# A change to a kernel

A Trainium2 kernel in Tile. Each change is traced through the code before it is run; then its result is given, and at the end why.

## The inputs

From the reference program:

~~~python
D_MODEL = 1024
BATCH = 1
SEQ = 256
DEPTH = 1
DEC_BATCH = 1
DEC_SEQ = 1024
PAST_LEN = 128
RET_HEADS = 4
RET_DK = 256
RET_DV = 256
RET_QK_W = RET_HEADS * RET_DK
RET_V_W = RET_HEADS * RET_DV
RET_CHUNK = 128
ROPE_BASE = 10000.0
POOL_WINDOWS = (2, 4, 8, 16)
POOL_GROUPS = 4
POOL_GW = 256
POOL_W = POOL_GROUPS * POOL_GW
MEM_TOKENS = 256
MEM_HEADS = 4
MEM_HD = 256
MEM_W = MEM_HEADS * MEM_HD
N_BRANCH = 3
D_FF = 2816
CONV_W = 3
EPS = 1e-6
IN_SPLITS = (RET_QK_W, 2 * RET_QK_W, 2 * RET_QK_W + RET_V_W, 2 * RET_QK_W + 2 * RET_V_W,
             2 * RET_QK_W + 2 * RET_V_W + POOL_W, 2 * RET_QK_W + 2 * RET_V_W + POOL_W + MEM_W)
IN_COLS = 2 * RET_QK_W + 2 * RET_V_W + POOL_W + MEM_W + N_BRANCH * D_MODEL
kernel_name = "hybrid_retention_pool_memory_encoder"
_drawn_inputs = setup_inputs
def setup_inputs(seed: int = 0) -> dict:
    key = jax.random.key(seed)
    ks = jax.random.split(key, 26)
    f32 = jnp.float32
    def nrm(k, shape, scale):
        return jax.random.normal(k, shape, f32) * scale
    def gain(k, shape):
        return 1.0 + 0.05 * jax.random.normal(k, shape, f32)
    decay_base = jnp.log(2.0 ** (5.0 + jnp.arange(RET_HEADS, dtype=f32)) - 1.0)
    L = DEPTH
    return {
        "x_prompt": nrm(ks[0], (BATCH, SEQ, D_MODEL), 1.0),
        "x_sample": nrm(ks[1], (DEC_BATCH, DEC_SEQ, D_MODEL), 1.0),
        "mem_prompt": nrm(ks[2], (BATCH, MEM_TOKENS, D_MODEL), 1.0),
        "mem_sample": nrm(ks[3], (DEC_BATCH, MEM_TOKENS, D_MODEL), 1.0),
        "g_mix_pre": gain(ks[4], (L, D_MODEL)),
        "g_mix_post": gain(ks[5], (L, D_MODEL)),
        "g_mem": gain(ks[6], (L, D_MODEL)),
        "w_in": nrm(ks[7], (L, D_MODEL, IN_COLS), D_MODEL ** -0.5),
        "decay_fwd": decay_base[None, :] + 0.1 * jax.random.normal(ks[8], (L, RET_HEADS), f32),
        "decay_bwd": decay_base[None, :] + 0.1 * jax.random.normal(ks[9], (L, RET_HEADS), f32),
        "ret_gn": gain(ks[10], (L, RET_V_W)),
        "w_ret_out": nrm(ks[11], (L, RET_V_W, D_MODEL), RET_V_W ** -0.5),
        "pool_w": nrm(ks[12], (L, POOL_GROUPS, POOL_GW, POOL_GW), POOL_GW ** -0.5),
        "pool_scale": gain(ks[13], (L, POOL_W)),
        "w_pool_out": nrm(ks[14], (L, POOL_W, D_MODEL), POOL_W ** -0.5),
        "w_mem_kv": nrm(ks[15], (L, D_MODEL, 2 * MEM_W), D_MODEL ** -0.5),
        "w_mem_out": nrm(ks[16], (L, MEM_W, D_MODEL), MEM_W ** -0.5),
        "w_o": nrm(ks[17], (L, D_MODEL, D_MODEL), D_MODEL ** -0.5),
        "g_ffn_pre": gain(ks[18], (L, D_MODEL)),
        "g_ffn_post": gain(ks[19], (L, D_MODEL)),
        "w_up": nrm(ks[20], (L, D_MODEL, 2 * D_FF), D_MODEL ** -0.5),
        "conv_w": nrm(ks[21], (L, CONV_W, 2 * D_FF), CONV_W ** -0.5),
        "conv_b": nrm(ks[22], (L, 2 * D_FF), 0.02),
        "w_down": nrm(ks[23], (L, D_FF, D_MODEL), D_FF ** -0.5),
    }
def setup_inputs(seed=0):
    import zlib
    import numpy as np
    out = dict(_drawn_inputs(seed))
    spreads = {}
    factors = {'g_mem': 8.0, 'conv_b': 3.553, 'ret_gn': 8.0, 'pool_scale': 8.0}
    for name, (base, spread) in spreads.items():
        noise = np.random.default_rng([zlib.crc32(name.encode()), seed]).standard_normal(out[name].shape)
        drawn = base * np.exp(spread * noise) if base else spread * noise
        out[name] = __import__('jax').numpy.asarray(drawn.astype(out[name].dtype))
    for name, factor in factors.items():
        out[name] = (out[name] * factor).astype(out[name].dtype)
    return out
~~~

## The kernel

This version passes the check below. Parts that the changes do not touch are left out, as marked.

~~~python
from contextlib import ExitStack
import concourse.bass as bass
import concourse.tile as tile
from concourse import mybir
from concourse._compat import with_exitstack
from concourse.masks import make_identity
F32 = mybir.dt.float32
F32R = mybir.dt.float32r
I32 = mybir.dt.int32
AF = mybir.ActivationFunctionType
ALU = mybir.AluOpType
AX = mybir.AxisListType
PSUM = bass.MemoryType.PSUM
DRAM = bass.MemoryType.DRAM
P = 128
D = 1024
TP = 256
TS = 1024
T = TP + TS
KC = D // P
NT = T // P
H = 4
HD = 256
MEM = 256
TM = 2 * MEM
C = 256
NCH = T // C
DFF = 2816
NF = DFF // P
EPS = 1e-6
WINDOWS = (2, 4, 8, 16)
GROUPS = ((0, 512), (512, 512), (1024, 256))
PAD = 16
PW = PAD + TP + PAD + TS + PAD
PCOLS = PW - 2 * PAD
SLOT = 2 * 2 * 642
PK = {}
# ... lines 38 to 42 left out
PK_W = _o
KCN = {}
# ... lines 45 to 49 left out
KC_W = _o
class Weights:
    RAW, RING = 2, 4
    def __init__(self, nc, pool, srcs):
        self.nc, self.pool, self.srcs = nc, pool, srcs
        self.raw, self.hl = {}, {}
        self.n_load = self.n_split = self.n_taken = self.n_done = 0
        self.limit = self.load_limit = len(srcs)
    def load(self):
        if self.n_load < self.load_limit and self.n_load < self.n_split + self.RAW:
            t = self.pool.tile([P, 1024], F32, tag="wr", name="wr", bufs=self.RAW)
            self.nc.sync.dma_start(out=t, in_=self.srcs[self.n_load])
            self.raw[self.n_load] = t
            self.n_load += 1
    def split(self):
        if not self.can_split():
            return
        if self.n_split >= self.n_load:
            self.load()
        h = self.pool.tile([P, 1024], F32R, tag="wh", name="wh", bufs=self.RING)
        l = self.pool.tile([P, 1024], F32R, tag="wl", name="wl", bufs=self.RING)
        self.split_to(h[:], l[:])
        self.hl[self.n_split - 1] = (h, l)
    def split_to(self, h, l):
        r = self.raw.pop(self.n_split)
        self.nc.scalar.activation(h, r[:], AF.Copy)
        self.nc.vector.tensor_tensor(out=l, in0=r[:], in1=h.bitcast(F32), op=ALU.subtract)
        self.n_split += 1
        self.load()
    def tick(self):
        self.load()
        self.split()
    def take(self, n=1):
        self.n_done = self.n_taken
        while self.n_split < self.n_taken + n:
            self.split()
        out = [self.hl.pop(self.n_taken + i) for i in range(n)]
        self.n_taken += n
        while self.n_split < self.n_taken + 2 and self.can_split():
            self.split()
        return out
    def can_split(self):
        return self.n_split < min(self.limit, self.load_limit, self.n_done + self.RING)
@with_exitstack
def encoder(ctx: ExitStack, tc: tile.TileContext, a: dict):
    nc = tc.nc
    const = ctx.enter_context(tc.tile_pool(name="const", bufs=1))
    dram = ctx.enter_context(tc.tile_pool(name="scratch", bufs=1, space=DRAM))
    wpool = ctx.enter_context(tc.tile_pool(name="w", bufs=1))
    big = ctx.enter_context(tc.tile_pool(name="big", bufs=1))
    ctx.enter_context(tc.manual_schedule())
    slots = {"n": 0, "bx": None}
    def slot(shape, dt=F32R):
        n = slots["n"]
        slots["n"] += 1
        pool, tag, bufs = (big, "b", 8) if n % 10 < 8 else (slots["bx"], "bx", 2)
        t = pool.tile([P, SLOT], dt, tag=tag, name=tag, bufs=bufs)
        size = 1
# ... lines 108 to 115 left out
    def hilo(src, hi, lo, scale=None):
        if scale is None:
            nc.scalar.activation(hi, src, AF.Copy)
            nc.vector.tensor_tensor(out=lo, in0=src, in1=hi.bitcast(F32), op=ALU.subtract)
        else:
            nc.scalar.activation(hi, src, AF.Copy, scale=scale)
            nc.vector.scalar_tensor_tensor(out=lo, in0=src, scalar=scale, in1=hi.bitcast(F32),
                                           op0=ALU.mult, op1=ALU.subtract)
    def mm3(out, ah, al, bh, bl, first, last):
        nc.tensor.matmul(out, ah, bh, start=first, stop=False)
        nc.tensor.matmul(out, ah, bl, start=False, stop=False)
        nc.tensor.matmul(out, al, bh, start=False, stop=last)
    def rsqrt(pool, v, n, mul):
        x = pool.tile([P, n], F32, tag=f"rsx{n}", name="rsx")
        y = pool.tile([P, n], F32, tag=f"rsy{n}", name="rsy", bufs=2)
        t = pool.tile([P, n], F32, tag=f"rst{n}", name="rst")
        nc.vector.tensor_scalar(out=x, in0=v, scalar1=mul, scalar2=EPS, op0=ALU.mult, op1=ALU.add)
        nc.vector.tensor_scalar(out=y[:].bitcast(I32), in0=x[:].bitcast(I32), scalar1=1, scalar2=None,
                                op0=ALU.logical_shift_right)
        nc.vector.tensor_scalar(out=y[:].bitcast(I32), in0=y[:].bitcast(I32), scalar1=-1.0,
                                scalar2=float(0x5F3759DF), op0=ALU.mult, op1=ALU.add)
        for _ in range(3):
            nc.vector.tensor_tensor(out=t, in0=y[:], in1=y[:], op=ALU.mult)
            nc.vector.scalar_tensor_tensor(out=t, in0=t[:], scalar=-0.5, in1=x[:], op0=ALU.mult, op1=ALU.mult)
            nc.vector.scalar_tensor_tensor(out=y, in0=t[:], scalar=1.5, in1=y[:], op0=ALU.add, op1=ALU.mult)
        return y
    def rsqrt_act(pool, v):
        s = pool.tile([P, 1], F32, tag="rqs", name="rqs")
        y = pool.tile([P, 1], F32, tag="rqy", name="rqy", bufs=2)
        t = pool.tile([P, 1], F32, tag="rqt", name="rqt")
        nc.scalar.activation(s, v, AF.Sqrt)
        nc.vector.reciprocal(out=y, in_=s[:])
        nc.vector.tensor_tensor(out=t, in0=y[:], in1=y[:], op=ALU.mult)
        nc.vector.scalar_tensor_tensor(out=t, in0=t[:], scalar=-0.5, in1=v, op0=ALU.mult, op1=ALU.mult)
        nc.vector.scalar_tensor_tensor(out=y, in0=t[:], scalar=1.5, in1=y[:], op0=ALU.add, op1=ALU.mult)
        return y
    w_in = a["w_in"]
    srcs = [a["w_kv"][i] for i in range(16)]
    srcs += [w_in[40 + i] for i in range(8)]
    srcs += [w_in[16 + i] for i in range(8)]
    for h in range(H):
        srcs += [w_in[32 + 2 * h], w_in[33 + 2 * h], w_in[2 * h], w_in[2 * h + 1]]
    srcs += [w_in[8 + i] for i in range(8)]
    srcs += [w_in[24 + i] for i in range(8)]
    srcs += [w_in[48 + i] for i in range(24)]
    srcs += [a["w_mem_out"][i] for i in range(8)]
    srcs += [a["w_pool_out"][i] for i in range(8)]
    srcs += [a["w_ret_out"][i] for i in range(8)]
    srcs += [a["w_o"][i] for i in range(8)]
    for _ in range(2):
        for p in range(NF):
            srcs += [a["w_up"][p], a["w_up"][NF + p]]
        srcs += [a["w_down"][i] for i in range(NF)]
    ws = Weights(nc, wpool, srcs)
    wo_at = len(srcs) - 2 * 3 * NF - KC
    ws.limit = wo_at
    ident = const.tile([P, P], F32, name="ident")
    make_identity(nc, ident[:])
    pk = const.tile([P, PK_W], F32, name="pk")
    kc = const.tile([P, KC_W], F32, name="kc")
    def col(name, i=0, n=1):
        o, _ = PK[name]
        return pk[:, o + i:o + i + n]
    def kcol(name):
        o, w = KCN[name]
        return kc[:, o:o + w]
    km_d = [dram.tile([P, 2, TM], F32, name=f"km{h}") for h in range(H)]
    vm_d = [dram.tile([P, 4, HD], F32, name=f"vm{h}") for h in range(H)]
    q_d = [dram.tile([P, NCH, 2, C], F32, name=f"qd{h}") for h in range(H)]
    k_d = [dram.tile([P, NCH, 2, C], F32, name=f"kd{h}") for h in range(H)]
    v_d = [dram.tile([P, NCH, 2, HD], F32, name=f"vd{h}") for h in range(H)]
    g_d = [dram.tile([P, 2, T], F32, name=f"gd{h}") for h in range(H)]
    st_d = [dram.tile([P, 6, 2, HD], F32, name=f"std{h}") for h in range(H)]
    om_d = [dram.tile([P, 2, T], F32, name=f"omd{h}") for h in range(H)]
    yp_d = [dram.tile([P, 2, T], F32, name=f"ypd{h}") for h in range(H)]
    yr_d = [dram.tile([P, 2, T], F32, name=f"yrd{h}") for h in range(H)]
    gate_d = [dram.tile([P, T], F32, name=f"gtd{i}") for i in range(24)]
    x2_d = [dram.tile([P, D], F32, name=f"x2d{i}") for i in range(NT)]
    h2_d = dram.tile([P, KC, T], F32, name="h2d")
    bg = []
    def tick(step=True):
        ws.tick()
        for g in list(bg) if step else ():
            try:
                next(g)
            except StopIteration:
                bg.remove(g)
    def drain():
        while bg:
            tick()
    zs = ExitStack()
    ps_mm = zs.enter_context(tc.tile_pool(name="ps_mm", bufs=4, space=PSUM))
    ps_ch = zs.enter_context(tc.tile_pool(name="ps_ch", bufs=4, space=PSUM))
    ds = ExitStack()
    dec = ds.enter_context(tc.tile_pool(name="dec", bufs=1))
    def bank(pool, shape, tag, name):
        t = pool.tile([P, 512], F32, tag=tag, name=name)
        n = 1
        for s in shape:
            n *= s
        v = t[:, 0:n]
        if len(shape) == 2:
            v = v.rearrange("p (a b) -> p a b", b=shape[1])
        return v
    def mmb(*shape):
        return bank(ps_mm, shape, "mm", "mm")
    def chb(*shape):
        return bank(ps_ch, shape, "ch", "ch")
    p0 = ExitStack()
    s0 = p0.enter_context(tc.tile_pool(name="s0", bufs=1))
    nc.scalar.dma_start(out=pk, in_=a["pk"])
    memT = []
    for c2 in range(4):
        t = s0.tile([P, 2, 2, TM], F32R, name=f"memT{c2}")
        for e in range(2):
            r = s0.tile([P, TM], F32, tag="mtr", name="mtr", bufs=4)
            nc.sync.dma_start(out=r, in_=a["memT"][:, 2 * c2 + e, :])
            if c2 == 0 and e == 0:
                ws.load()
            hilo(r[:], t[:, e, 0, :], t[:, e, 1, :], col("g_mem", 2 * c2 + e))
            memT.append(t[:, e])
        if c2 == 0:
            ws.split()
    mss = s0.tile([P, 4], F32, name="mss")
    mrb = s0.tile([P, TM], F32, name="mrb")
    xss = s0.tile([P, NT], F32, name="xss")
    def load_x(src, i):
        r = s0.tile([P, T], F32, tag="xr", name="xr", bufs=4)
        nc.sync.dma_start(out=r[:, 0:D], in_=src)
        return r
    def square(r, acc):
        nc.scalar.activation(r[:, 0:D], r[:, 0:D], AF.Square, accum_out=acc)
    mr = [load_x(a["mem"][:, i, :], i) for i in range(4)]
    for i in range(4):
        square(mr[i], mss[:, i:i + 1])
    mrs = rsqrt(s0, mss[:], 4, 1.0 / D)
    nc.sync.dma_start(out=kc, in_=a["kc"])
    def x_stats():
        rs = {i: load_x(a["x"][i], i) for i in range(2)}
        yield
        for i in range(NT):
            square(rs.pop(i), xss[:, i:i + 1])
            if i + 2 < NT:
                rs[i + 2] = load_x(a["x"][i + 2], i)
            if i % 2:
                yield
        xrs = rsqrt(s0, xss[:], NT, 1.0 / D)
        def load_t(c):
            rs[c] = s0.tile([P, T], F32, tag="xr", name="xr", bufs=4)
            nc.sync.dma_start(out=rs[c], in_=a["xT"][:, c, :])
        load_t(0)
        load_t(1)
        yield
        xrb = s0.tile([P, T], F32, name="xrb")
        for o, n in GROUPS:
            b = chb(n)
            for i in range(n // P):
                t = o // P + i
                nc.tensor.transpose(b[:, i * P:(i + 1) * P], xrs[:, t:t + 1].to_broadcast([P, P]), ident[:])
            nc.vector.tensor_copy(xrb[:, o:o + n], b)
        for c in range(KC):
            if c + 2 < KC:
                load_t(c + 2)
            r = rs.pop(c)
            nc.vector.tensor_tensor(out=r, in0=r[:], in1=xrb[:], op=ALU.mult)
            s = slot([2, T])
            hilo(r[:], s[:, 0, :], s[:, 1, :], col("g_mix_pre", c))
            hT.append(s)
            yield
    lg = dec.tile([P, 2 * H], F32, name="lg")
    kdec = dec.tile([P, 2, H, 2], F32, name="kdec")
    qdec = dec.tile([P, 2, H, 2], F32, name="qdec")
    cdec = dec.tile([P, 2 * H], F32, name="cdec")
    dtab = dec.tile([P, H, 2, C], F32, name="dtab")
    def decay_tables():
        d = col("decay_fwd", 0, 2 * H)
        u, s, s2, r = (s0.tile([P, 2 * H], F32, name=f"lg{i}") for i in range(4))
        nc.vector.tensor_scalar(out=u, in0=d, scalar1=-1.0, scalar2=None, op0=ALU.mult)
        nc.vector.tensor_tensor(out=u, in0=u[:], in1=d, op=ALU.min)
        nc.scalar.activation(u, u[:], AF.Exp)
        nc.vector.tensor_scalar(out=s, in0=u[:], scalar1=2.0, scalar2=None, op0=ALU.add)
        nc.vector.reciprocal(out=s, in_=s[:])
        nc.vector.tensor_tensor(out=s, in0=s[:], in1=u[:], op=ALU.mult)
        nc.vector.tensor_tensor(out=s2, in0=s[:], in1=s[:], op=ALU.mult)
        nc.vector.tensor_scalar(out=r, in0=s2[:], scalar1=2.0 / 19, scalar2=2.0 / 17, op0=ALU.mult, op1=ALU.add)
        for k in range(7, -1, -1):
            nc.vector.tensor_tensor(out=r, in0=r[:], in1=s2[:], op=ALU.mult)
            nc.vector.tensor_scalar(out=r, in0=r[:], scalar1=2.0 / (2 * k + 1), scalar2=None, op0=ALU.add)
        nc.vector.tensor_tensor(out=r, in0=r[:], in1=s[:], op=ALU.mult)
        nc.vector.tensor_scalar(out=u, in0=d, scalar1=0.0, scalar2=None, op0=ALU.min)
        nc.vector.tensor_tensor(out=lg, in0=u[:], in1=r[:], op=ALU.subtract)
        yield
        nc.scalar.activation(cdec, lg[:], AF.Exp, scale=float(C))
        for h in range(H):
            for dr in range(2):
                sc = lg[:, dr * H + h:dr * H + h + 1]
                nc.scalar.activation(qdec[:, dr, h, :], kcol("cmi" if dr else "ip1"), AF.Exp, scale=sc)
                nc.scalar.activation(kdec[:, dr, h, :], kcol("j" if dr else "cm1j"), AF.Exp, scale=sc)
        kd = kdec[:].rearrange("p a b c -> p (a b c)")
        nc.vector.tensor_scalar(out=kd, in0=kd, scalar1=HD ** -0.5, scalar2=None, op0=ALU.mult)
        yield
        rel = s0.tile([P, 2, 2 * C], F32, name="rel")
        nc.sync.dma_start(out=rel, in_=a["rel"])
        for h in range(H):
            dt = dtab[:, h].rearrange("p a b -> p (a b)")
            nc.vector.tensor_scalar(out=dt, in0=rel[:, 0, :], scalar1=lg[:, h:h + 1], scalar2=None, op0=ALU.mult)
            nc.vector.scalar_tensor_tensor(out=dt, in0=rel[:, 1, :], scalar=lg[:, H + h:H + h + 1], in1=dt,
                                           op0=ALU.mult, op1=ALU.add)
            nc.scalar.activation(dt, dt, AF.Exp)
            nc.vector.tensor_scalar(out=dt, in0=dt, scalar1=HD ** -0.5, scalar2=None, op0=ALU.mult)
            yield
    hT = []
    prep = x_stats()
    bg.append(prep)
    bg.append(decay_tables())
    with tc.tile_pool(name="st0", bufs=3) as stp:
        done = []
        for m in range(8):
            (wh, wl), = ws.take()
            b = mmb(TM)
            for c in range(KC):
                mm3(b, wh[:, c * P:(c + 1) * P], wl[:, c * P:(c + 1) * P], memT[c][:, 0, :], memT[c][:, 1, :],
                    c == 0, c == KC - 1)
            done.append((m, b))
            if m == 2:
                rb = chb(TM)
                for i in range(4):
                    nc.tensor.transpose(rb[:, i * P:(i + 1) * P], mrs[:, i:i + 1].to_broadcast([P, P]), ident[:])
                nc.vector.tensor_copy(mrb, rb)
            if m > 1:
                for m2, b in done:
                    o = stp.tile([P, TM], F32, tag="st", name="st")
                    nc.vector.tensor_tensor(out=o, in0=b, in1=mrb[:], op=ALU.mult)
                    nc.gpsimd.dma_start(out=km_d[m2 // 2][:, m2 % 2, :], in_=o[:])
                done = []
            tick()
        for h in range(H):
            w2 = ws.take(2)
            for j in range(2):
                b = mmb(2, HD)
                for i in range(2):
                    ts = slice((2 * j + i) * P, (2 * j + i + 1) * P)
                    for c in range(KC):
                        wh, wl = (w[:, (c % 4) * HD:(c % 4 + 1) * HD] for w in w2[c // 4])
                        mm3(b[:, i, :], memT[c][:, 0, ts], memT[c][:, 1, ts], wh, wl, c == 0, c == KC - 1)
                o = stp.tile([P, TM], F32, tag="st", name="st")
                for i in range(2):
                    nc.scalar.activation(o[:, i * HD:(i + 1) * HD], b[:, i, :], AF.Copy,
                                         scale=mrs[:, 2 * j + i:2 * j + i + 1])
                nc.gpsimd.dma_start(out=vm_d[h][:, 2 * j:2 * j + 2, :],
                                    in_=o[:].rearrange("p (a b) -> p a b", b=HD))
                tick()
    drain()
    p0.close()
    def fm_groups(wh, wl, src, groups=GROUPS):
        for o, n in groups:
            b = mmb(n)
            for c in range(KC):
                cs = slice(c * P, (c + 1) * P)
                mm3(b, wh[:, cs], wl[:, cs], src[c][:, 0, o:o + n], src[c][:, 1, o:o + n], c == 0, c == KC - 1)
            yield o, n, b
    def fm_kouter(wh, wl, src):
        bs = [mmb(n) for _, n in GROUPS]
        for c in range(KC):
            cs = slice(c * P, (c + 1) * P)
            for (o, n), b in zip(GROUPS, bs):
                mm3(b, wh[:, cs], wl[:, cs], src[c][:, 0, o:o + n], src[c][:, 1, o:o + n], c == 0, c == KC - 1)
        return [(o, n, b) for (o, n), b in zip(GROUPS, bs)]
    pa = ExitStack()
    mp = pa.enter_context(tc.tile_pool(name="memp", bufs=1))
    mq = {}
    mq_done = set()
    def mem_chain():
        jobs = [(h, j) for h in range(H) for j in range(NCH)]
        kraw, vraw, khl, vhl, qs, pr, pt = {}, {}, {}, {}, {}, {}, {}
        def load_k(h):
            kraw[h] = mp.tile([P, 2, TM], F32, tag="kraw", name="kraw")
            nc.sync.dma_start(out=kraw[h], in_=km_d[h][:])
        def load_v(h):
            vraw[h] = mp.tile([P, 4, HD], F32, tag="vraw", name="vraw")
            nc.sync.dma_start(out=vraw[h], in_=vm_d[h][:])
        def split_k(h):
            t = khl[h] = mp.tile([P, 2, 2, TM], F32R, tag="khl", name="khl")
            hilo(kraw.pop(h)[:], t[:, 0], t[:, 1])
            if h + 1 < H:
                load_k(h + 1)
        def split_v(h):
            t = vhl[h] = mp.tile([P, 2, 4, HD], F32R, tag="vhl", name="vhl")
            hilo(vraw.pop(h)[:], t[:, 0], t[:, 1])
            if h + 1 < H:
                load_v(h + 1)
        def split_q(n):
            h, j = jobs[n]
            t = qs[n] = mp.tile([P, 2, 2, C], F32R, tag="qhl", name="qhl", bufs=2)
            hilo(mq[h][:, :, j * C:(j + 1) * C], t[:, 0], t[:, 1])
        def scores(n):
            h, j = jobs[n]
            q, k, mo = qs.pop(n), khl[h], (MEM if j else 0)
            b = chb(2, MEM)
            for i in range(2):
                for d in range(2):
# ... lines 417 to 419 left out
            mx = mp.tile([P, 2], F32, tag="mx", name="mx", bufs=2)
            sm = mp.tile([P, 2], F32, tag="sm", name="sm", bufs=2)
            e = pr[n] = mp.tile([P, 2, MEM], F32, tag="pr", name="pr", bufs=2)
            nc.vector.tensor_reduce(out=mx, in_=b, axis=AX.X, op=ALU.max)
            nc.vector.tensor_scalar(out=mx, in0=mx[:], scalar1=-(HD ** -0.5), scalar2=None, op0=ALU.mult)
            for i in range(2):
                nc.scalar.activation(e[:, i, :], b[:, i, :], AF.Exp, scale=HD ** -0.5, bias=mx[:, i:i + 1],
                                     accum_out=sm[:, i:i + 1])
            nc.vector.reciprocal(out=sm, in_=sm[:])
# ... lines 429 to 431 left out
        def transp(n):
            e = pr.pop(n)
            b = chb(2, C)
            for m in range(2):
                for i in range(2):
                    nc.tensor.transpose(b[:, m, i * P:(i + 1) * P], e[:, i, m * P:(m + 1) * P], ident[:])
            t = pt[n] = mp.tile([P, 2, 2, C], F32R, tag="pt", name="pt", bufs=2)
            hilo(b, t[:, 0], t[:, 1])
        def pv(n):
            h, j = jobs[n]
            t, v, mo = pt.pop(n), vhl[h], (2 if j else 0)
            b = chb(2, C)
            for d in range(2):
                ds = slice(d * P, (d + 1) * P)
                for m in range(2):
                    mm3(b[:, d, :], v[:, 0, mo + m, ds], v[:, 1, mo + m, ds], t[:, 0, m, :], t[:, 1, m, :],
                        m == 0, m == 1)
            o = mp.tile([P, 2, C], F32, tag="om", name="om", bufs=2)
            nc.scalar.activation(o, b, AF.Copy)
            nc.gpsimd.dma_start(out=om_d[h][:, :, j * C:(j + 1) * C], in_=o[:])
# ... lines 452 to 462 left out
        while t < n + 2:
# ... lines 464 to 482 left out
            yield
    bg.append(mem_chain())
    for h in range(H):
        while h >= 2 and h - 2 not in mq_done:
            tick()
        t = mp.tile([P, 2, T], F32, tag="mq", name="mq", bufs=2)
# ... lines 489 to 495 left out
    for h in range(H):
        w2 = ws.take(2)
        for j in range(NCH):
            b = mmb(2, HD)
            for i in range(2):
                ts = slice((2 * j + i) * P, (2 * j + i + 1) * P)
# ... lines 502 to 504 left out
            o = mp.tile([P, 2, HD], F32, tag="vst", name="vst", bufs=2)
# ... lines 506 to 511 left out
    pp = pb.enter_context(tc.tile_pool(name="poolp", bufs=1))
    cos = pp.tile([P, T], F32, name="cos")
    sin = pp.tile([P, T], F32, name="sin")
    pin = {}
    def pool_chain():
        pieces = ((PAD, 0, TP), (PAD + TP + PAD, TP, TS))
        for g, w in enumerate(WINDOWS):
            pr = pp.tile([P, 2, HD], F32, tag="pwr", name="pwr")
            nc.sync.dma_start(out=pr, in_=a["pool_w"][:, g])
            ph = pp.tile([P, 2, 2, HD], F32R, tag="pwh", name="pwh")
            yield
            hilo(pr[:], ph[:, 0], ph[:, 1])
            dh = []
            for c in range(2):
# ... lines 526 to 530 left out
                while step < w:
                    t = pp.tile([P, PW], F32, tag=f"ps{step in (2, 8)}", name="ps")
                    if step == 1:
                        lo += 1
                        nc.vector.tensor_tensor(out=t[:, lo:hi], in0=cur[:, lo - 1:hi - 1], in1=cur[:, lo:hi],
                                                op=ALU.add)
                    else:
                        k = step // 2
                        lo, hi = lo + k, hi - k
# ... lines 540 to 545 left out
                for s, _, n in pieces:
                    e0 = cur[:, s:s + w // 2]
                    nc.vector.tensor_tensor(out=e0, in0=e0, in1=kcol(f"s{w}"), op=ALU.mult)
                    if w > 2:
                        e1 = cur[:, s + n - w // 2 + 1:s + n]
                        nc.vector.tensor_tensor(out=e1, in0=e1, in1=kcol(f"e{w}"), op=ALU.mult)
                    else:
                        e1 = cur[:, s + n - w // 2:s + n]
                r = cur[:, PAD:PW - PAD]
                nc.vector.scalar_tensor_tensor(out=r, in0=r, scalar=1.0 / w, in1=x[:, PAD:PW - PAD],
                                               op0=ALU.mult, op1=ALU.subtract)
                t = pp.tile([P, 2, PCOLS], F32R, tag="dh", name="dh", bufs=2)
                used.add(2 * g + c)
                hilo(r, t[:, 0], t[:, 1])
                dh.append(t)
                yield
            for e in range(2):
                es = slice(e * P, (e + 1) * P)
                for s, o, n in ((0, 0, TP), (TP + PAD, TP, 512), (TP + PAD + 512, TP + 512, 512)):
                    b = chb(n)
                    for c in range(2):
                        mm3(b, ph[:, 0, c, es], ph[:, 1, c, es], dh[c][:, 0, s:s + n], dh[c][:, 1, s:s + n],
                            c == 0, c == 1)
                    y = pp.tile([P, 512], F32, tag="ypo", name="ypo", bufs=2)
                    nc.scalar.activation(y[:, 0:n], b, AF.Copy, scale=col("pool_scale", 2 * g + e))
                    nc.gpsimd.dma_start(out=yp_d[g][:, e, o:o + n], in_=y[:, 0:n])
                    if s:
                        yield
    nc.sync.dma_start(out=cos, in_=a["cos"])
    nc.sync.dma_start(out=sin, in_=a["sin"])
    bg.append(pool_chain())
    used = set()
    def pool_unit(m):
# ... lines 579 to 581 left out
        t = pp.tile([P, PW], F32, tag="pin", name="pin", bufs=2)
        for s in (0, PAD + TP, PW - PAD):
            nc.gpsimd.memset(t[:, s:s + PAD], 0.0)
        for o, n, b in fm_groups(wh, wl, hT):
            if o == 0:
                nc.scalar.activation(t[:, PAD:PAD + TP], b[:, 0:TP], AF.Copy)
                nc.scalar.activation(t[:, 2 * PAD + TP:2 * PAD + n], b[:, TP:n], AF.Copy)
            else:
                nc.scalar.activation(t[:, 2 * PAD + o:2 * PAD + o + n], b, AF.Copy)
            if o == GROUPS[-1][0]:
                pin[(m // 2, m % 2)] = t
            tick()
    def rotary_unit(dst):
        w2 = ws.take(2)
        for (o, n, b1), (_, _, b2) in zip(fm_groups(*w2[0], hT), fm_groups(*w2[1], hT)):
            c, s = cos[:, o:o + n], sin[:, o:o + n]
            r = pp.tile([P, n // C, 2, C], F32, tag=f"rot{n}", name="rot", bufs=2 if n == 512 else 1)
            t1 = pp.tile([P, 512], F32, tag="rt1", name="rt1")
            t2 = pp.tile([P, 512], F32, tag="rt2", name="rt2")
# ... lines 601 to 615 left out
    def state_chain(sp):
# ... lines 617 to 619 left out
        def load(n):
            if n < len(jobs):
                h, c = jobs[n]
                kr[n] = sp.tile([P, 2, C], F32, tag="k1", name="k1", bufs=2)
                vr[n] = sp.tile([P, 2, HD], F32, tag="v1", name="v1", bufs=2)
                nc.sync.dma_start(out=kr[n], in_=k_d[h][:, c])
                nc.sync.dma_start(out=vr[n], in_=v_d[h][:, c])
        def prepare(n):
            h, c = jobs[n]
            k, v = kr.pop(n), vr.pop(n)
            b = chb(2, HD)
            for i in range(2):
                for d in range(2):
                    nc.tensor.transpose(b[:, i, d * P:(d + 1) * P], k[:, d, i * P:(i + 1) * P], ident[:])
            t = kt[n] = sp.tile([P, 2, 2, HD], F32R, tag="k1hl", name="k1hl", bufs=2)
            hilo(b, t[:, 0], t[:, 1])
            vt[n] = {}
            for dr in range(2):
                if c == (1 if dr else NCH - 1):
                    continue
                u = vt[n][dr] = sp.tile([P, 2, 2, HD], F32R, tag=f"v1hl{dr}", name="v1hl", bufs=2)
                for i in range(2):
                    hilo(v[:, i, :], u[:, 0, i, :], u[:, 1, i, :], kdec[:, dr, h, i:i + 1])
        def product(n):
            h, c = jobs[n]
            k, vv = kt.pop(n), vt.pop(n)
            for dr, v in vv.items():
                b = chb(2, HD)
                for d in range(2):
                    ds = slice(d * P, (d + 1) * P)
# ... lines 650 to 652 left out
                if dr == 0:
                    s = sp.tile([P, 2, HD], F32, tag="sf", name="sf", bufs=2)
                    if c == 1:
                        nc.vector.tensor_copy(s, b)
                    else:
                        nc.vector.scalar_tensor_tensor(out=s, in0=sf[h][:], scalar=cd, in1=b,
                                                       op0=ALU.mult, op1=ALU.add)
                    sf[h] = s
                    nc.gpsimd.dma_start(out=st_d[h][:, c - 1], in_=s[:])
                else:
                    s = sb[c] = sp.tile([P, 2, HD], F32, tag=f"sb{c}", name="sb")
# ... lines 664 to 680 left out
    with tc.tile_pool(name="rgp", bufs=1) as rp:
        bg.append(state_chain(rp))
        for m in range(8):
            (wh, wl), = ws.take()
            for o, n, b in fm_groups(wh, wl, hT):
                s = rp.tile([P, 512], F32, tag="sig", name="sig", bufs=2)
                y = rp.tile([P, 512], F32, tag="gst", name="gst", bufs=3)
# ... lines 688 to 693 left out
    def ret_chain(rp):
        jobs = [(h, c) for h in range(H) for c in range(NCH)]
        raw, qkv, st, sts, yn = {}, {}, {}, {}, {}
        def sides(c):
            return ([0] if c > 1 else []) + ([1] if 0 < c < NCH - 1 else [])
        def load(n):
            if n >= len(jobs):
# ... lines 701 to 703 left out
            for nm, src in (("q", q_d[h][:, c]), ("k", k_d[h][:, c]), ("v", v_d[h][:, c])):
                r[nm] = rp.tile([P, 2, C], F32, tag=f"{nm}r", name="qkvr")
                nc.sync.dma_start(out=r[nm], in_=src)
            for dr in sides(c):
                r[dr] = rp.tile([P, 2, HD], F32, tag=f"s{dr}r", name="sr")
                nc.sync.dma_start(out=r[dr], in_=st_d[h][:, (3 + c - 1) if dr else c - 2])
            r["g"] = rp.tile([P, 2, C], F32, tag="gr", name="gr", bufs=3)
            nc.sync.dma_start(out=r["g"], in_=g_d[h][:, :, c * C:(c + 1) * C])
        def split(n):
            if n >= len(jobs):
                return
            q = qkv[n] = {}
            for nm in ("k", "q", "v"):
                q[nm] = rp.tile([P, 2, 2, C], F32R, tag=f"{nm}hl", name="qkvhl", bufs=1 if nm == "k" else 2)
                hilo(raw[n][nm][:], q[nm][:, 0], q[nm][:, 1])
        def scores(n):
            h, c = jobs[n]
            q, k = qkv[n]["q"], qkv[n]["k"]
            b = chb(2, C)
            for j in range(2):
                js = slice(j * P, (j + 1) * P)
                for d in range(2):
                    mm3(b[:, j, :], k[:, 0, d, js], k[:, 1, d, js], q[:, 0, d, :], q[:, 1, d, :], d == 0, d == 1)
            s = rp.tile([P, 2, C], F32, tag="str", name="str")
            t = st[n] = rp.tile([P, 2, 2, C], F32R, tag="sthl", name="sthl")
            nc.vector.tensor_tensor(out=s, in0=b, in1=dtab[:, h], op=ALU.mult)
            hilo(s[:], t[:, 0], t[:, 1])
            for dr in sides(c):
                u = sts[n, dr] = rp.tile([P, 2, 2, HD], F32R, tag=f"s{dr}hl", name="shl")
                hilo(raw[n][dr][:], u[:, 0], u[:, 1])
        def output(n):
            h, c = jobs[n]
            q, v, t = qkv[n]["q"], qkv[n]["v"], st.pop(n)
            bi = chb(2, HD)
            for i in range(2):
                ts = slice(i * P, (i + 1) * P)
                for j in range(2):
                    mm3(bi[:, i, :], t[:, 0, j, ts], t[:, 1, j, ts], v[:, 0, j, :], v[:, 1, j, :], j == 0, j == 1)
            y = yn[n] = rp.tile([P, 2, HD], F32, tag="y", name="y", bufs=2)
            src = bi
            for dr in sides(c):
                s = sts.pop((n, dr))
                b = chb(2, HD)
                for i in range(2):
                    ts = slice(i * P, (i + 1) * P)
# ... lines 749 to 757 left out
            bs = rp.tile([P, 2, 6], F32, tag="bs", name="bs")
            ag = rp.tile([P, 2, 2], F32, tag="ag", name="ag")
            for i in range(2):
                nc.vector.bn_stats(out=bs[:, i, :], in_=src[:, i, :])
                nc.vector.bn_aggr(out=ag[:, i, :], in_=bs[:, i, :])
            rs = rsqrt(rp, ag[:, :, 1], 2, 1.0)
            for i in range(2):
                nc.vector.tensor_scalar(out=y[:, i, :], in0=src[:, i, :], scalar1=ag[:, i, 0:1],
                                        scalar2=rs[:, i:i + 1], op0=ALU.subtract, op1=ALU.mult)
        def transp(n):
            h, c = jobs[n]
            y = yn.pop(n)
            b = chb(2, C)
            for e in range(2):
                for i in range(2):
                    nc.tensor.transpose(b[:, e, i * P:(i + 1) * P], y[:, i, e * P:(e + 1) * P], ident[:])
            o = rp.tile([P, 2, C], F32, tag="yo", name="yo", bufs=2)
            nc.vector.tensor_tensor(out=o, in0=b, in1=raw.pop(n)["g"][:], op=ALU.mult)
            nc.gpsimd.dma_start(out=yr_d[h][:, :, c * C:(c + 1) * C], in_=o[:])
# ... lines 777 to 792 left out
    def gate_unit(m, pool, step):
        (wh, wl), = ws.take()
        for o, n, b in fm_groups(wh, wl, hT):
            gate_out(m, pool, o, n, b)
            tick(step and (n == 512 or m == 0))
    def gate_out(m, pool, o, n, b):
        y = pool.tile([P, 512], F32, tag="gate", name="gate", bufs=3) if pool else stile(n)
        y = y[:]
        nc.scalar.activation(y[:, 0:n], b, AF.Sigmoid)
        nc.gpsimd.dma_start(out=gate_d[m][:, o:o + n], in_=y[:, 0:n])
    rs_ = ExitStack()
    rp = rs_.enter_context(tc.tile_pool(name="rtp", bufs=1))
    bg.append(ret_chain(rp))
    m = 0
    while bg:
        gate_unit(m, rp, True)
        m += 1
    rs_.close()
    ds.close()
    slots["bx"] = ctx.enter_context(tc.tile_pool(name="bx", bufs=1))
    op = ctx.enter_context(tc.tile_pool(name="outp", bufs=1))
    accs = ExitStack()
    accp = accs.enter_context(tc.tile_pool(name="acc", bufs=1))
    acc = [accp.tile([P, T], F32, name=f"acc{i}") for i in range(KC)]
    def xtile():
        return op.tile([P, D], F32, tag="x", name="x", bufs=3)
    def stile(n):
        if n == 512:
            return op.tile([P, 512], F32, tag="h2s", name="h2s", bufs=2)
        return op.tile([P, 256], F32, tag="gate256", name="gate256")
    def load_branch(src, cs):
        out = []
        for c in cs:
            s = slot([2, T])
            for o in (0, T // 2):
                r = xtile()
                nc.sync.dma_start(out=r[:, 0:T // 2], in_=src[c // 2][:, c % 2, o:o + T // 2])
                hilo(r[:, 0:T // 2], s[:, 0, o:o + T // 2], s[:, 1, o:o + T // 2])
            out.append(s)
        return out
    def load_wo(n):
        out = []
        while ws.n_split < wo_at:
            ws.split()
        for _ in range(n):
            s = slot([2, D])
            if ws.n_split >= ws.n_load:
                ws.load()
            ws.split_to(s[:, 0, :], s[:, 1, :])
            out.append(s)
        return out
    def gain(src):
        t = op.tile([P, D], F32, tag="gpost", name="gpost")
        nc.sync.dma_start(out=t, in_=src.to_broadcast([P, D]))
        return t
    branches = ((2, om_d), (1, yp_d), (0, yr_d))
    if True:
        nxt = load_branch(om_d, range(2))
        for c in range(2, KC):
            nc.sync.dma_start(out=acc[c], in_=om_d[c // 2][:, c % 2, :])
        while m < 23:
            gate_unit(m, None, False)
# ... lines 855 to 857 left out
        for c in range(2, KC):
            s = slot([2, T])
            hilo(acc[c][:], s[:, 0, :], s[:, 1, :])
            nxt.append(s)
        for o, n, b in groups:
            gate_out(23, None, o, n, b)
            ws.tick()
        zs.close()
        ps_f = ctx.enter_context(tc.tile_pool(name="ps_f", bufs=8, space=PSUM))
        ps_mm = ps_f
        def merge(br, m, o, n, b, gt):
            if br == 2:
                nc.vector.tensor_tensor(out=acc[m][:, o:o + n], in0=b, in1=gt[:, 0:n], op=ALU.mult)
            else:
                nc.vector.tensor_tensor(out=gt[:, 0:n], in0=b, in1=gt[:, 0:n], op=ALU.mult)
                nc.vector.tensor_tensor(out=acc[m][:, o:o + n], in0=acc[m][:, o:o + n], in1=gt[:, 0:n], op=ALU.add)
        def load_gate(br, m, o, n):
            gt = stile(n)
            nc.sync.dma_start(out=gt[:, 0:n], in_=gate_d[br * 8 + m][:, o:o + n])
            return gt
        for bi, (br, _) in enumerate(branches):
            bT = nxt
            for m in range(KC):
                (wh, wl), = ws.take()
                if m in (0, KC - 1):
                    gts = [load_gate(br, m, o, n) for o, n in GROUPS]
                    groups = fm_kouter(wh, wl, bT)
                    if m:
                        if br:
                            nxt += load_branch(branches[bi + 1][1], range(2, KC))
                        else:
                            wo += load_wo(KC - 4)
                            late = list(zip(groups, gts))
                            groups = ()
                    for (o, n, b), gt in zip(groups, gts):
                        merge(br, m, o, n, b, gt)
                        ws.tick()
                else:
                    gt = load_gate(br, m, *GROUPS[0])
                    for i, (o, n, b) in enumerate(fm_groups(wh, wl, bT)):
                        nx = load_gate(br, m, *GROUPS[i + 1]) if i < 2 else None
                        merge(br, m, o, n, b, gt)
                        gt = nx
                        ws.tick()
                if m == KC - 3:
                    if br:
                        nxt = load_branch(branches[bi + 1][1], range(2))
                    else:
                        wo = load_wo(2)
                        gpost = gain(a["g_mix_post"])
    def fbank():
        return ps_f.tile([P, 512], F32, tag="mm", name="f")
    lp = accs.enter_context(tc.tile_pool(name="lhs", bufs=1))
    def finish(t, bs):
        x = xtile()
        nc.sync.dma_start(out=x, in_=a["x"][t])
        u = xtile()
        v = xtile()
        ss = op.tile([P, 3], F32, tag="ss", name="ss", bufs=2)
# ... lines 917 to 936 left out
        for hf in range(2):
            b = fbank()[:].rearrange("p (a b) -> p a b", b=P)
            for i in range(4):
                c = 4 * hf + i
                nc.tensor.transpose(b[:, i, :], v[:, c * P:(c + 1) * P], ident[:])
            s = op.tile([P, 4, P], F32, tag="h2s", name="h2s", bufs=2)
            nc.scalar.activation(s, b, AF.Copy)
            nc.gpsimd.dma_start(out=h2_d[:, 4 * hf:4 * hf + 4, t * P:(t + 1) * P], in_=s[:])
            yield
    def h2_raw(c, base, r):
        w = min(642, T - base)
        nc.sync.dma_start(out=r[:, 0:w], in_=h2_d[:, c, base:base + w])
        return r[:, 0:w], w
    def h2_split(c, raw):
        r, w = raw
        if c % 2 == 0:
            hx.append(slot([2, 2, 642]))
        s = hx[c // 2]
        hilo(r, s[:, c % 2, 0, 0:w], s[:, c % 2, 1, 0:w], col("g_ffn_pre", c))
    def wraw():
        return wpool.tile([P, 1024], F32, tag="wr", name="wr", bufs=Weights.RAW)
    LA = 3
    order = [(t, c) for t in range(NT) for c in range(KC)]
    lh = {}
    def acc_split(n):
        if n < len(order):
            t, c = order[n]
            l = lh[n] = lp.tile([P, 2, P], F32R, tag="lh", name="lh", bufs=LA + 1)
            hilo(acc[c][:, t * P:(t + 1) * P], l[:, 0, :], l[:, 1, :])
    def step():
        for g in list(bg):
            try:
                next(g)
            except StopIteration:
                bg.remove(g)
    def late_merge(i):
        (o, n, b), gt = late[i]
        merge(0, KC - 1, o, n, b, gt)
# ... lines 975 to 979 left out
    for n, (t, c) in enumerate(order):
# ... lines 981 to 999 left out
        if c == KC - 1:
            bg.append(finish(t, bs))
        pos = (t - 7) * KC + c
        sched = {6: 0, 8: 1, 10: 2, 12: 3, 18: 4, 19: 5, 21: 6, 22: 7}
# ... lines 1004 to 1012 left out
    fp = ctx.enter_context(tc.tile_pool(name="ffn", bufs=1))
# ... lines 1014 to 1018 left out
    def conv(b, s, n, o, m, u, first, last):
        z = fp.tile([P, 384], F32, tag=f"z{u}", name="z", bufs=2)
        wi = 3 * (u * NF + m)
        ce = o - s
        nc.scalar.activation(z[:, 0:n], b[:, ce:ce + n], AF.Identity, scale=col("conv_w", wi + 1),
                             bias=col("conv_b", u * NF + m))
        l = 1 if first else 0
        nc.vector.scalar_tensor_tensor(out=z[:, l:n], in0=b[:, ce + l - 1:ce + n - 1], scalar=col("conv_w", wi),
                                       in1=z[:, l:n], op0=ALU.mult, op1=ALU.add)
        r = n - 1 if last else n
        nc.vector.scalar_tensor_tensor(out=z[:, 0:r], in0=b[:, ce + 1:ce + 1 + r], scalar=col("conv_w", wi + 2),
                                       in1=z[:, 0:r], op0=ALU.mult, op1=ALU.add)
        return z
    def last_half(i, hf, b, res, ss):
        cs = slice(hf * 512, (hf + 1) * 512)
        nc.vector.tensor_tensor(out=res[i][:, cs], in0=b, in1=gpost2[0][:, cs], op=ALU.mult)
        nc.scalar.activation(b, b, AF.Square, scale=D ** -0.5, accum_out=ss[:, hf, i:i + 1])
    def close_tile(t, res, rs, x):
        for h in range(2):
            cs = slice(h * 512, (h + 1) * 512)
            nc.vector.scalar_tensor_tensor(out=res[:, cs], in0=res[:, cs], scalar=rs, in1=x[:, cs],
                                           op0=ALU.mult, op1=ALU.add)
            (nc.gpsimd if h else nc.sync).dma_start(out=a["out"][t][:, cs], in_=res[:, cs])
    def load_x2(t):
        x = xtile()
        nc.sync.dma_start(out=x, in_=x2_d[t][:])
        return x
    def close_first(res, ss):
        yield
        nc.vector.tensor_tensor(out=ss[:, 0, :], in0=ss[:, 0, :], in1=ss[:, 1, :], op=ALU.add)
        rs = rsqrt(fp, ss[:, 0, :], 5, 1.0)
        xs = {0: load_x2(0)}
        yield
        for i in range(5):
            if i < 4:
                xs[i + 1] = load_x2(i + 1)
            close_tile(i, res[i], rs[:, i:i + 1], xs.pop(i))
            yield
    for hb, (base, tok0, groups) in enumerate(halves):
        gs, gls = [], {}
        last = 2 * NF - (6 if hb else 0)
        def g_split(n):
            if n >= 2 * NF:
                return
            if n < last:
                g = fp.tile([P, 2, 640], F32R, tag="gl", name="gl", bufs=3)[:]
            elif n % 2 == 0:
                gls["pair"] = slot([2, 2, 640])
                g = gls["pair"][:, 0]
            else:
                g = gls["pair"][:, 1]
            hilo(gs[n % NF], g[:, 0, :], g[:, 1, :])
            gls[n] = g
        for m in range(NF):
            if m % 4 == 0:
                gt = slot([min(4, NF - m), 640], F32)
            gs.append(gt[:, m % 4, :])
            w2 = ws.take(2)
            if m == NF - 1:
                for k in range(2):
                    g_split(k)
            for s, wd, o, n in groups:
                zz = []
                for u in range(2):
# ... lines 1083 to 1085 left out
                    for c in range(KC):
                        cs = slice(c * P, (c + 1) * P)
                        x = hx[c // 2][:, c % 2]
                        mm3(b[:, 0:wd], wh[:, cs], wl[:, cs], x[:, 0, so:so + wd], x[:, 1, so:so + wd],
                            c == 0, c == KC - 1)
                    zz.append(conv(b, s, n, o, m, u, o in (0, TP), o + n in (TP, T)))
                    ws.tick()
                nc.scalar.activation(zz[0][:, 0:n], zz[0][:, 0:n], AF.Gelu_apprx_tanh)
                nc.vector.tensor_tensor(out=gs[m][:, o - tok0:o - tok0 + n], in0=zz[0][:, 0:n],
                                        in1=zz[1][:, 0:n], op=ALU.mult)
                step()
        while bg:
            step()
        if hb == 0:
            gpost2.append(gain(a["g_ffn_post"]))
        ss = fp.tile([P, 2, 5], F32, tag="fss", name="fss", bufs=2)
        res = [fp.tile([P, D], F32, tag=f"res{i}", name="res") for i in range(5)]
        bs = [fbank()[:] for _ in range(5)]
        held = []
        def product(i, n, w):
            k, gl = n % NF, gls[n]
            ts = slice(i * P, (i + 1) * P)
            cs = slice((k % 2) * 512, (k % 2 + 1) * 512)
            mm3(bs[i], gl[:, 0, ts], gl[:, 1, ts], w[0][:, cs], w[1][:, cs], k == 0, k == NF - 1)
        for n in range(2 * NF):
# ... lines 1111 to 1119 left out
            if n < last:
                for i in range(5):
                    product(i, n, w)
                del gls[n]
            else:
                held.append((n, held_w[(n - last) // 2]))
            ws.tick()
            if hb == 0 and n >= 24 and n % 2 == 0:
# ... lines 1128 to 1136 left out
        for i in range(5):
# ... lines 1138 to 1140 left out
            if hb:
# ... lines 1142 to 1146 left out
                if i + 3 < 5:
                    xs.append(load_x2(5 + i + 3))
        if hb == 0:
            bg.append(close_first(res, ss))
def _unit_fm(w, np):
    k, n = w.shape
    return w.reshape(k // P, P, n // P, P).transpose(2, 1, 0, 3).reshape(n // P, P, k)
def _unit_tm(w, np):
    k, n = w.shape
    t = w.reshape(k // P // 4, 4, P, n // HD, HD).transpose(3, 0, 2, 1, 4)
    return t.reshape(n // HD * (k // P // 4), P, 4 * HD)
def _prepare(i, np):
# ... lines 1159 to 1172 left out
    d = {
        "x": x.reshape(NT, P, D),
        "xT": x.T.reshape(KC, P, T).transpose(1, 0, 2),
        "mem": mem.reshape(4, P, D).transpose(1, 0, 2),
        "memT": mem.T.reshape(KC, P, TM).transpose(1, 0, 2),
        "w_in": np.concatenate([_unit_fm(w_in[:, :2048], np), _unit_tm(w_in[:, 2048:3072], np),
                                _unit_fm(w_in[:, 3072:], np)], 0),
# ... lines 1180 to 1192 left out
    pos = np.concatenate([p, p + P], 1)
    kc = [pos + 1, C - 1 - pos, C - pos, pos]
    for w in WINDOWS:
        kc.append(np.broadcast_to(w / (np.arange(w // 2) + w // 2), (P, w // 2)))
    for w in WINDOWS:
        kc.append(np.broadcast_to(w / np.arange(w - 1, w // 2, -1), (P, w // 2 - 1)))
    d["kc"] = np.concatenate(kc, 1).astype(f32)
    jj = pos[:, :, None]
    ii = np.arange(C, dtype=f32)[None, None, :]
# ... lines 1202 to 1208 left out
def kernel(**inputs):
# ... lines 1210 to 1214 left out
    a = {k[:-3]: nc.dram_tensor(k, v.shape, mybir.dt.from_np(v.dtype), kind="ExternalInput").ap()
         for k, v in arrays.items()}
    a["out"] = nc.dram_tensor("out_all", (NT, P, D), F32, kind="ExternalOutput").ap()
# ... lines 1218 to 1223 left out
~~~

## The check

Each version is built for the chip and then run in the instruction-level simulator with its race detector on. The run must end, and the outputs must be finite and agree with the reference within bounds. A version can fail by a data race, a semaphore race, a deadlock, NaN or inf, wrong values, a read of memory that it has not written, or a refusal by the build. The simulator fills memory that was never written with NaN and refuses most reads of bytes that still belong to an earlier tile. Tile gives a tile its slot at its first write; tiles of one tag take their slots in the order in which the code first writes them, while other ready work may be reordered; a deadlock over slots is found when the kernel is built.

## Change 1, to the kernel above

~~~diff
--- before.py
+++ after.py
@@ -171,6 +171,8 @@
     ws.limit = wo_at
     ident = const.tile([P, P], F32, name="ident")
     make_identity(nc, ident[:])
+    warm = const.tile([P, 1], F32, name="warm")
+    nc.scalar.activation(warm, ident[:, 0:1], AF.Exp)
     pk = const.tile([P, PK_W], F32, name="pk")
     kc = const.tile([P, KC_W], F32, name="kc")
     def col(name, i=0, n=1):
@@ -246,11 +248,18 @@
     def square(r, acc):
         nc.scalar.activation(r[:, 0:D], r[:, 0:D], AF.Square, accum_out=acc)
     mr = [load_x(a["mem"][:, i, :], i) for i in range(4)]
-    for i in range(4):
-        square(mr[i], mss[:, i:i + 1])
-    mrs = rsqrt(s0, mss[:], 4, 1.0 / D)
-    nc.sync.dma_start(out=kc, in_=a["kc"])
+    mst = {}
+    nc.scalar.dma_start(out=kc, in_=a["kc"])
+    def mem_stats():
+        yield
+        for i in range(4):
+            square(mr[i], mss[:, i:i + 1])
+            if i == 1:
+                yield
+        mst["r"] = rsqrt(s0, mss[:], 4, 1.0 / D)
+        yield
     def x_stats():
+        yield
         rs = {i: load_x(a["x"][i], i) for i in range(2)}
         yield
         for i in range(NT):
@@ -265,7 +274,6 @@
             nc.sync.dma_start(out=rs[c], in_=a["xT"][:, c, :])
         load_t(0)
         load_t(1)
-        yield
         xrb = s0.tile([P, T], F32, name="xrb")
         for o, n in GROUPS:
             b = chb(n)
@@ -326,28 +334,30 @@
             yield
     hT = []
     prep = x_stats()
+    bg.append(mem_stats())
     bg.append(prep)
     bg.append(decay_tables())
     with tc.tile_pool(name="st0", bufs=3) as stp:
         done = []
         for m in range(8):
             (wh, wl), = ws.take()
-            b = mmb(TM)
+            b = (chb if m % 2 else mmb)(TM)
             for c in range(KC):
                 mm3(b, wh[:, c * P:(c + 1) * P], wl[:, c * P:(c + 1) * P], memT[c][:, 0, :], memT[c][:, 1, :],
                     c == 0, c == KC - 1)
             done.append((m, b))
-            if m == 2:
+            if m == 4:
+                mrs = mst["r"]
                 rb = chb(TM)
                 for i in range(4):
                     nc.tensor.transpose(rb[:, i * P:(i + 1) * P], mrs[:, i:i + 1].to_broadcast([P, P]), ident[:])
                 nc.vector.tensor_copy(mrb, rb)
-            if m > 1:
-                for m2, b in done:
+            if m >= 4:
+                for m2, b in done[:2]:
                     o = stp.tile([P, TM], F32, tag="st", name="st")
                     nc.vector.tensor_tensor(out=o, in0=b, in1=mrb[:], op=ALU.mult)
                     nc.gpsimd.dma_start(out=km_d[m2 // 2][:, m2 % 2, :], in_=o[:])
-                done = []
+                done = done[2:]
             tick()
         for h in range(H):
             w2 = ws.take(2)
~~~

### Trace

1. The diff, hunk by hunk.
- Hunk 1: adds the `const` tile `warm` [P, 1] F32, written by a ScalarE `Exp` that reads `ident[:, 0:1]`.
- Hunk 2: moves the four `square(mr[i], ...)` and the `rsqrt` (tags `rsx4`, `rsy4`, `rst4`) into the generator `mem_stats`. The `kc` load moves from the sync queue to the scalar queue. `x_stats` gains a leading `yield`. Touches `mss`, tag `xr` (bufs=4) and `mst`.
- Hunk 3: removes the `yield` after `load_t(1)`. Touches tags `xr` and `ch`.
- Hunk 4: `mem_stats` goes first in `bg`. Odd `m` take their bank from `chb`. The `mrb` build moves from `m == 2` to `m == 4`. Evacuation starts at `m >= 4`, two banks per trip. Touches tags `mm` (4 banks), `ch` (4 banks), `st` and `km_d`.

2. `warm`. `make_identity` writes `ident` on the line before. The activation is F32, SBUF to SBUF, on ScalarE, and yields 1 or e. Nothing reads `warm`. It delays the `pk` DMA on the same queue until `ident` is written, and `ident` depends on nothing from ScalarE's later instructions in the printed code.

3. `kc`. The source and destination dtypes match, so the load is a plain copy, which the scalar queue may issue. Its first reader is `kcol("ip1")` in the second step of `decay_tables`, traced later, and Tile orders that read after the DMA.

4. Generator timing. `tick()` runs once at the end of each `m`. Tick k below is the tick at the end of trip m = k. The order within a tick is `mem_stats`, `x_stats`, `decay_tables`.
- Tick 0: both stats generators only yield.
- Tick 1: squares of `mr[0]`, `mr[1]`; then loads of x0, x1.
- Tick 2: squares of `mr[2]`, `mr[3]`, `mst["r"] = rsqrt(...)`; then squares of x0, x1 and loads of x2, x3.
- Ticks 3, 4, 5: squares of x2 to x7 and loads of x4 to x9; `mem_stats` ends at tick 3.
- Tick 6: squares of x8, x9, yield at `i == 9`.
- Tick 7: `rsqrt`, `load_t(0)`, `load_t(1)`, three `chb(n)`, then `c = 0`.

5. Is `mst["r"]` set before `mrs = mst["r"]` at m = 4? It is set at tick 2, two trips earlier. All four columns of `mss` are written at ticks 1 and 2 ahead of the `rsqrt`. The V loop reads the same `mrs`. Tag `rsy4` is distinct from `rsy10`, so `xrs` does not take its slot.

6. Tag `xr`, four slots, all held by `mr[0..3]` at the start. Does any load need a slot whose last reader is traced later?
- Tick 1 frees `mr[0]` and `mr[1]` first, then x0 and x1 take two slots; live: `mr[2]`, `mr[3]`, x0, x1.
- Tick 2 frees `mr[2]` and `mr[3]` before x2 and x3 load; the live count falls to two.
- Tick 7 holds xT0, xT1 and xT2, three tiles.
Every release is traced before the load that needs it, because `bg.append(mem_stats())` precedes `bg.append(prep)`.

7. Tag `mm`. b0, b2 and b4 are written before any evacuation: 3 of 4 banks. The trip m = 4 releases b0 and m = 5 releases b2. At m = 6, b6 joins b4, and b4 is released in that trip. The count never exceeds 3 in the `m` loop.

8. Tag `ch`.
- b1 and b3 are held when `rb = chb(TM)` is written at m = 4: 3 banks.
- `tensor_copy(mrb, rb)` frees `rb`, and the evacuation frees b1.
- m = 5: b3 and b5 are live, and b3 is freed.
- m = 7: b5 and b7 are live; what is freed follows from step 9.
- Tick 7 asks for three banks, each freed by `tensor_copy(xrb[:, o:o + n], b)`. With b7 still held that makes 4 of 4.
No slot deadlock arises here.

9. The `done` list. Does every bank reach `km_d`? Each trip appends one entry; from m = 4 each trip removes up to two through `done[:2]` and `done = done[2:]`.
- m = 0..3: `done` grows to [0, 1, 2, 3].
- m = 4: [0, 1, 2, 3, 4]; stores 0, 1; leaves [2, 3, 4].
- m = 5: [2, 3, 4, 5]; stores 2, 3; leaves [4, 5].
- m = 6: [4, 5, 6]; stores 4, 5; leaves [6].
- m = 7: [6, 7]; stores 6, 7; leaves [].
Four trips of two give eight stores. `km_d[m2 // 2][:, m2 % 2, :]` covers all four heads and both halves, so `load_k(h)` reads written bytes.

10. Correction to step 8: b5 is freed at m = 6 and b7 at m = 7, before tick 7. At m = 7 only b7 is live in `ch`, and tick 7 finds all four banks released by earlier-traced reads.

11. Accumulation. Each `b` is a full [P, 512] F32 tile, one bank. Its first matmul has `start=first` with `c == 0`. The Trainium skill, page "PSUM — Partial Sum Buffer", states that such a matmul clears the written-bits of its own bank only. A finished sum held in another bank for up to four trips is untouched by the transposes into `rb`. `mrb` is written at m = 4 before its first reader in that same trip.

12. Cross-queue cycle under `manual_schedule`. Can an instruction wait on one queued behind it?
- The x0 load on sync waits for the square of `mr[0]`, traced earlier on ScalarE. That square waits for the `mr[0]` load and, in queue order, for the `split_to` copies traced before it. Those wait for `wr` loads and `wh` slots released by matmuls of earlier trips (`n_done + RING`).
- The transposes at m = 4 wait for `mrs`, traced at tick 2.
- Tick 7's transposes on TensorE wait for `xrs`, traced just before them.
Each of these waits points backwards in trace order, so they form no cycle.

13. The removed `yield`. `x_stats` gains one yield at the top and loses one, so its PSUM stage stays at tick 7 and `c = 1..7` follow at ticks 8 to 14, inside the eight V-loop ticks. `drain()` completes anything left before `p0.close()`. `xrb` is fully written (0:512, 512:1024, 1024:1280) before `c = 0` reads it. The body of `slot` is partly left out; its call order is unchanged.

14. Space. `warm` adds one padded column per partition to `const`, which lives for the whole kernel. The total cannot be formed from the printed lines. PSUM stays at 4 + 4 banks.

15. Weighing. No step reached a fault. The riskiest new access is the delayed evacuation of the held banks, closed by `done[:2]` with `done = done[2:]` draining to empty at m = 7. Next comes the `xr` slot handover at tick 1, closed by the order of the `bg.append` lines. The residual risk is SBUF space for `warm`. The version should pass.

Verdict before the run: it passes the check (chance of passing: 88 in 100).

### Result

The version passed the check.

## Why change 1 passed

A near version read memory that it had not written, or went out of bounds:

~~~text
RuntimeError: Attempt to read data for sbuf tensor kc_76 (id: 9) accessed memory that's uninitialized
~~~

From that version to this one:

~~~diff
--- before.py
+++ after.py
@@ -250,4 +250,5 @@
     mr = [load_x(a["mem"][:, i, :], i) for i in range(4)]
     mst = {}
+    nc.scalar.dma_start(out=kc, in_=a["kc"])
     def mem_stats():
         yield
@@ -257,5 +258,4 @@
                 yield
         mst["r"] = rsqrt(s0, mss[:], 4, 1.0 / D)
-        nc.sync.dma_start(out=kc, in_=a["kc"])
         yield
     def x_stats():
~~~

The tightest place is the position of the `kc` load in trace order once the memory statistics became a generator. `kc` is first read in the second step of `decay_tables`, by `nc.scalar.activation(qdec[:, dr, h, :], kcol("cmi" if dr else "ip1"), AF.Exp, scale=sc)`. `tick()` advances each generator once per trip of `m`, so that step is traced at the end of trip m = 1.

The passing version issues `nc.scalar.dma_start(out=kc, in_=a["kc"])` before the `m` loop, ahead of every tick. The activation then has an earlier writer to wait for.

The near version placed `nc.sync.dma_start(out=kc, in_=a["kc"])` inside `mem_stats`, after `mst["r"] = rsqrt(...)`. That line follows two yields, so it is traced at the end of trip m = 2, one tick after the readers. The message says that a read of `kc_76` met uninitialized memory. It names no instruction; the reader is likely the first `qdec` activation.

The rule comes from the code's trace order and the message: a read is ordered only after writes traced before it. The position decides the case; the two versions also differ in the queue, and no run of this change with the early load on the sync queue is shown. On a chip the near version would likely build `qdec` and `kdec` from stale SBUF bytes (not run).

The trace in hindsight. Step 3 decided it: the `kc` load is traced before its first reader. It did not give that reader's tick, the end of m = 1, which is what sinks the near version. Step 9's drain count holds.

Step 6's count holds: at tick 2 the squares of `mr[2]` and `mr[3]` leave x0 and x1 live, and the tick ends with x2 and x3.

Step 8's "b5 and b7 are live" at m = 7 was false: only b7 is, as step 10 corrected. Its "With b7 still held that makes 4 of 4" was false too: b7 is evacuated in trip m = 7, before tick 7, as step 10 also says. Step 13 rested on the left-out `slot`. The pass settles step 14's space doubt.

To carry over. When setup code moves into generators advanced by a shared tick, number the tick of each load and of its first reader in every other generator, and check that the load is traced first.
